# A change to a kernel

A Trainium2 kernel in Tile for eight cores. Each change is traced through the code before it is run; then its result is given, and at the end why.

## The inputs

From the reference program:

~~~python
D_MODEL = 1024
BATCH = 1
SEQ = 512
DEPTH = 1
PLE_DIM = 256
D_FF = 4 * D_MODEL
EPS = 1e-6
RET_HEADS = 4
RET_DK = 128
RET_DV = 256
RET_CHUNK = 128
RET_QK = RET_HEADS * RET_DK
RET_V = RET_HEADS * RET_DV
ATT_PATTERNS = ((128, 1), (512, 4), (2048, 16))
N_GROUPS = len(ATT_PATTERNS)
ATT_HEADS = 4
ATT_HD = 128
ATT_W = ATT_HEADS * ATT_HD
ROPE_THETA = 10000.0
N_BRANCH = 2
IN_SIZES = (RET_QK, RET_QK, RET_V, RET_V,
            N_GROUPS * ATT_W, N_GROUPS * ATT_W, N_GROUPS * ATT_W,
            N_BRANCH * D_MODEL)
D_IN = int(sum(IN_SIZES))
IN_OFFSETS = tuple(int(o) for o in np.cumsum(IN_SIZES)[:-1])
kernel_name = "hybrid_gated_retention_dilated_attn_block"
_drawn_inputs = setup_float32
def setup_float32(seed: int = 0) -> dict:
    key = jax.random.key(0)
    ks = jax.random.split(key, 20)
    f32 = jnp.float32
    def nrm(k, shape, scale):
        return jax.random.normal(k, shape, f32) * scale
    def gain(k, shape):
        return 1.0 + 0.02 * jax.random.normal(k, shape, f32)
    return {
        "x": nrm(ks[0], (BATCH, SEQ, D_MODEL), 1.0),
        "p": nrm(ks[1], (DEPTH, BATCH, SEQ, PLE_DIM), 1.0),
        "w_in": nrm(ks[2], (DEPTH, D_MODEL, D_IN), D_MODEL ** -0.5),
        "b_gate": nrm(ks[3], (DEPTH, N_BRANCH * D_MODEL), 0.01),
        "g_mix": gain(ks[4], (DEPTH, D_MODEL)),
        "q_gain": gain(ks[5], (DEPTH, N_GROUPS, ATT_HD)),
        "k_gain": gain(ks[6], (DEPTH, N_GROUPS, ATT_HD)),
        "ret_gn": gain(ks[7], (DEPTH, RET_V)),
        "w_ret_out": nrm(ks[8], (DEPTH, RET_V, D_MODEL), RET_V ** -0.5),
        "w_att_out": nrm(ks[9], (DEPTH, ATT_W, D_MODEL), ATT_W ** -0.5),
        "w_o": nrm(ks[10], (DEPTH, D_MODEL, D_MODEL), D_MODEL ** -0.5),
        "g_mlp": gain(ks[11], (DEPTH, D_MODEL)),
        "w_up": nrm(ks[12], (DEPTH, D_MODEL, D_FF), D_MODEL ** -0.5),
        "w_down": nrm(ks[13], (DEPTH, D_FF, D_MODEL), D_FF ** -0.5),
        "g_ple": gain(ks[14], (DEPTH, D_MODEL)),
        "w_ple_proj": nrm(ks[15], (DEPTH, PLE_DIM, D_MODEL), PLE_DIM ** -0.5),
        "w_ple_gate": nrm(ks[16], (DEPTH, D_MODEL, D_MODEL), D_MODEL ** -0.5),
    }
def setup_float32(seed=0):
    import zlib
    import numpy as np
    out = dict(_drawn_inputs(seed))
    spreads = {}
    factors = {'b_gate': 28.29,
     'g_mix': 4.202,
     'q_gain': 39.781,
     'k_gain': 39.525,
     'ret_gn': 21.755,
     'g_mlp': 12.223,
     'g_ple': 200.0,
     'p': 8.0,
     'w_ple_proj': 8.0,
     'w_ple_gate': 8.0}
    for name, (base, spread) in spreads.items():
        noise = np.random.default_rng([zlib.crc32(name.encode()), seed]).standard_normal(out[name].shape)
        drawn = base * np.exp(spread * noise) if base else spread * noise
        out[name] = __import__('jax').numpy.asarray(drawn.astype(out[name].dtype))
    for name, factor in factors.items():
        out[name] = (out[name] * factor).astype(out[name].dtype)
    return out
def setup_inputs():
    return {k: jnp.asarray(v).astype(jnp.bfloat16) for k, v in setup_float32(0).items()}
~~~

## The kernel

This version passes the check below.

~~~python
import numpy as np
import concourse.bass as bass
from concourse import mybir
import concourse.tile as tile
BF = mybir.dt.bfloat16
F32 = mybir.dt.float32
A = mybir.ActivationFunctionType
OP = mybir.AluOpType
G8 = [list(range(8))]
EPS = 1e-6
def input_shard_spec():
    eight = ("core_a", "core_b", "hbm")
    return {
        "w_up": (None, None, eight),
        "w_down": (None, eight, None),
    }
def _slots(par):
    return [par, par + 2, 1 - par, 3 - par]
def _tables():
    import ml_dtypes
    bf = ml_dtypes.bfloat16
    t = np.arange(128)
    att_f = 10000.0 ** (-np.arange(0, 128, 2, dtype=np.float32) / 128)
    ret_f = (1.0 / (10000.0 ** np.linspace(0.0, 1.0, 64, dtype=np.float32))).astype(np.float32)
    rope = np.zeros((2, 128, 2, 4, 128), np.float32)
    masks = np.zeros((2, 128, 2, 6, 128), np.float32)
    MI = ((0, 1, 3, 1, 4, 5), (2, 0, 2, 3, 4, 5))
    rmask = np.zeros((2, 128, 4, 128), np.float32)
    gam = np.zeros((8, 128, 6), np.float32)
    x = t[:, None] - t[None, :]
    for par in range(2):
        sl = _slots(par)
        for s, r in enumerate(sl):
            pos = (4 * t + r).astype(np.float32)
            for i, f in enumerate((att_f, ret_f)):
                ang = (pos[:, None] * f[None, :].astype(np.float32)).astype(np.float64)
                c, sn = np.cos(ang), np.sin(ang)
                rope[par, :, i, s] = np.concatenate([c, sn], 1)
        kinds = []
        for delta in (0, -1, 1, 2 * par - 1):
            d = 4 * x + delta
            kinds.append(np.where((d >= 0) & (d <= 128), 0, -1e30))
        kinds.append(np.where(x >= 0, 0, -1e30))
        kinds.append(np.where((x >= 0) & (x % 4 == 0), 0, -1e30))
        for b in range(2):
            for i in range(6):
                masks[par, :, b, i] = kinds[MI[b][i]]
        for i, delta in enumerate((-1, 0, 2 * par - 1, 0)):
            rmask[par, :, i] = (4 * x + delta >= 0).T
        for h in range(4):
            lg = np.log1p(-np.exp2(-5.0 - h))
            for b in range(2):
                gam[2 * h + par, :, b] = np.exp(lg * (4 * t + sl[b]))
            for s in range(4):
                gam[2 * h + par, :, 2 + s] = np.exp(-lg * (4 * t + sl[s])) * 128 ** -0.5
    return (rope.reshape(2, 128, -1), masks.reshape(2, 128, -1).astype(bf),
            rmask.reshape(2, 128, -1).astype(bf), gam)
def kernel(tc, ins, outs):
    nc = tc.nc
    out = outs[0]
    rope_np, mask_np, rmask_np, gam_np = _tables()
    rope_d = nc.inline_tensor(rope_np, name="rope_tab")
    mask_d = nc.inline_tensor(mask_np, name="mask_tab")
    rmask_d = nc.inline_tensor(rmask_np, name="rmask_tab")
    gam_d = nc.inline_tensor(gam_np, name="gam_tab")
    import ml_dtypes
    ident_d = nc.inline_tensor(np.eye(128, dtype=np.float32).astype(ml_dtypes.bfloat16), name="ident_tab")
    pid = nc.sync.partition_id()
    par = nc.sync.snap(pid % 2)
    hd = nc.sync.snap(pid // 2)
    from contextlib import ExitStack
    with ExitStack() as ctx:
        pool = ctx.enter_context(tc.sbuf_pool(name="main", bufs=1))
        wk = ctx.enter_context(tc.sbuf_pool(name="wk", bufs=3))
        psp = ctx.enter_context(tc.psum_pool(name="ps", bufs=1))
        def T(shape, dt, name, tag=None):
            return pool.tile(shape, dt, name=name, tag=tag or name)
        rot_ = {"z": 0, "t": 0}
        def zps(name="z"):
            rot_["z"] = (rot_["z"] + 1) % 4
            return psp.tile([128, 512], F32, name=name, tag="z%d" % rot_["z"], bufs=1)
        def tps(name="tp"):
            rot_["t"] ^= 1
            return psp.tile([128, 8, 128], BF, name=name, tag="tb" if rot_["t"] else "ta", bufs=1)
        def sps(name="s"):
            return psp.tile([128, 1024], F32, name=name, tag="s", bufs=1)
        ld = nc.sync.dma_start
        x = ins["x"][0]
        w_in = ins["w_in"][0].rearrange("(k p) n -> p k n", p=128)
        ident = T([128, 128], BF, "ident")
        nc.scalar.dma_start(out=ident[:], in_=ident_d[:, :])
        nc.scalar.preload_act_table_set("natural_log_exp_and_others")
        vecs = T([26, 128], BF, "vecs")
        nc.scalar.dma_start(out=vecs[0:8, :], in_=ins["g_mix"].rearrange("o (c p) -> (o c) p", p=128))
        nc.scalar.dma_start(out=vecs[8:16, :], in_=ins["g_mlp"].rearrange("o (c p) -> (o c) p", p=128))
        nc.scalar.dma_start(out=vecs[16:24, :], in_=ins["g_ple"].rearrange("o (c p) -> (o c) p", p=128))
        gains = T([128, 2, 3, 128], BF, "gains")
        xall = T([128, 4, 1024], BF, "xall", "R1")
        xs = [xall[:, s, :] for s in range(4)]
        xv = x.rearrange("(t r) d -> t r d", r=4)
        resid = [par, par + 2, 1 - par, 3 - par]
        def ld_x(s):
            ld(out=xs[s], in_=xv[:, bass.ds(resid[s], 1), :].rearrange("t o d -> t (o d)"))
        wQ = T([128, 8, 1024], BF, "wQ", "R2")
        wV = T([128, 8, 384], BF, "wV")
        wRVG = T([128, 8, 512], BF, "wRVG", "R3")
        wG = T([128, 8, 256], BF, "wG")
        def ldw(tile_, j, base, width=128, reg=None):
            reg = hd if reg is None else reg
            ld(out=tile_[:, :, j:j + width], in_=w_in[:, :, bass.ds(reg * width + base, width)])
        AQ, AK, AV, GL = 3072, 4608, 6144, 7680
        rope = T([128, 2, 4, 128], F32, "rope", "R4")
        def ld_rope(i):
            ld(out=rope[:, i].rearrange("p s c -> p (s c)"),
               in_=rope_d[bass.ds(par, 1), :, i * 512:(i + 1) * 512].rearrange("o p f -> p (o f)"))
        gam = T([128, 6], F32, "gam")
        mask = T([128, 2, 6, 128], BF, "mask")
        rm4 = T([128, 4, 128], BF, "rm4")
        gnb = T([128, 256], BF, "gnb")
        bg = ins["b_gate"].rearrange("o (c p) -> (o c) p", p=128)
        ld(out=vecs[24:26, :], in_=bg[bass.ds(pid * 2, 2), :])
        ld_x(0)
        ld_x(1)
        ldw(wQ, 0, AK)
        ld_x(2)
        ld_x(3)
        ldw(wRVG, 0, 1024, 256)
        ld_rope(0)
        for a, nm in ((1, "k_gain"), (0, "q_gain")):
            ld(out=gains[:, a].rearrange("p g c -> p (g c)"),
               in_=ins[nm].rearrange("o g c -> o (g c)").broadcast_to([128, 384]))
        ldw(wQ, 128, AQ)
        ldw(wQ, 256, AQ + 512)
        ldw(wQ, 384, AK + 512)
        ldw(wQ, 512, AQ + 1024)
        ldw(wQ, 640, AK + 1024)
        ldw(wQ, 768, 512)
        ld_rope(1)
        ld(out=gam[:], in_=gam_d[bass.ds(pid, 1), :, :].rearrange("o p f -> p (o f)"))
        ldw(wQ, 896, 0)
        ldw(wV, 0, AV)
        ld(out=mask[:].rearrange("p b m c -> p (b m c)"), in_=mask_d[bass.ds(par, 1), :, :].rearrange("o p f -> p (o f)"))
        ldw(wV, 128, AV + 512)
        ldw(wV, 256, AV + 1024)
        ld(out=rm4[:].rearrange("p m c -> p (m c)"), in_=rmask_d[bass.ds(par, 1), :, :].rearrange("o p f -> p (o f)"))
        ldw(wRVG, 256, 2048, 256)
        ld(out=gnb[:], in_=ins["ret_gn"][0:1, bass.ds(hd * 256, 256)].broadcast_to([128, 256]))
        ldw(wG, 0, GL, 256, pid)
        xo = T([64, 1024], BF, "xo")
        po = T([64, 256], BF, "po")
        ld(out=xo[:], in_=x[bass.ds(pid * 64, 64), :])
        ld(out=po[:], in_=ins["p"][0, 0][bass.ds(pid * 64, 64), :])
        wro = T([128, 8, 1024], BF, "wro")
        wao = T([128, 4, 1024], BF, "wao")
        wo = T([128, 8, 1024], BF, "wo")
        wup = T([128, 8, 512], BF, "wup")
        wdn = T([128, 4, 1024], BF, "wdn")
        def ldbig(tile_, src, n):
            v = src.rearrange("(k p) n -> p k n", p=128)
            for k in range(0, n, 2):
                ld(out=tile_[:, k:k + 2, :], in_=v[:, k:k + 2, :])
        ldbig(wro, ins["w_ret_out"][0], 8)
        ldbig(wao, ins["w_att_out"][0], 4)
        ldbig(wo, ins["w_o"][0], 4)
        epst = T([128, 1], F32, "epst")
        nc.vector.memset(epst[:], EPS)
        fill = T([128, 512], BF, "fill")
        nc.vector.memset(fill[:], 0.0)
        mhalf = T([128, 2], F32, "mhalf")
        nc.vector.memset(mhalf[:], -0.5)
        ones = T([128, 128], BF, "ones")
        nc.vector.memset(ones[:], 1.0)
        onesf = T([128, 128], F32, "onesf")
        nc.vector.memset(onesf[:], 1.0)
        nl128 = T([128, 1], F32, "nl128")
        nc.vector.memset(nl128[:], -float(np.log(128.0)))
        identf = T([128, 128], F32, "identf")
        st = T([128, 64], F32, "st")
        def rsq(dst, src, n):
            nc.scalar.activation(dst, src, A.Ln, scale=1.0 / n, bias=epst[:])
            return nc.scalar.activation(dst, dst, A.Exp, scale=-0.5)
        def warm(n, after=None):
            w = sps("warm")
            with (tc.issue_after(after.ins) if after is not None else ExitStack()):
                for i in range(n):
                    nc.tensor.matmul(w[:, 0:512], fill[:, 0:128], fill[:], start=True, stop=True)
        warm(7)
        gmv = T([128, 26], F32, "gmv")
        gm, vec = gmv[:, 0:8], gmv[:, 8:26]
        hT = T([128, 8, 512], BF, "hT", "R5")
        lnm = T([128, 4], F32, "lnm")
        lnr = T([128, 4], F32, "lnr")
        rho = T([128, 4], F32, "rho")
        rho2 = T([128, 4], F32, "rho2")
        rhoh = T([128, 4], F32, "rhoh")
        gamr = T([128, 6], F32, "gamr")
        ss = T([128, 4, 8], F32, "ss")
        rr = T([128, 4, 8], F32, "rr")
        qkT = T([128, 6, 2, 128], BF, "qkT")
        k0T = T([128, 2, 128], BF, "k0T")
        rT = T([128, 6, 128], BF, "rT")
        v = T([128, 4, 3, 128], BF, "v")
        rv = T([128, 4, 256], BF, "rv")
        sg = T([128, 2, 256], F32, "sg")
        rhob = T([128, 512], F32, "rhob")
        RST = T([128, 4, 256], BF, "RST")
        yo = T([128, 2, 3, 128], BF, "yo")
        my = T([128, 4], F32, "my")
        nb = T([128, 2], F32, "nb")
        send = T([128, 8, 224], BF, "send")
        gain_of = [gains[:, 1, 0, :], gains[:, 0, 0, :], gains[:, 0, 1, :], gains[:, 1, 1, :], gains[:, 0, 2, :], gains[:, 1, 2, :]]
        w2 = lambda ap: ap.rearrange("p (u c) -> p u c", u=2)
        u2 = lambda ap: ap.rearrange("p j (u c) -> p j u c", u=2)
        SC = 128 ** -0.5
        H = {}
        tasks = {}
        def task(eng, name, dur, deps, fn, *args):
            assert name not in tasks, name
            tasks[name] = (eng, dur, deps.split(), lambda: fn(*args))
        def bank(key, tag, shape=(128, 512), dt=F32):
            H[key] = psp.tile(list(shape), dt, name=key, tag=tag, bufs=1)
            return H[key]
        load = dict(x0=3.8, x1=4.6, k0=6.1, x2=6.8, x3=7.6, rv=9.2, ropeA=10.0, gains=10.6, q0=12.0, q1=13.5, k1=14.9, q2=16.4,
                    k2=17.9, rk=19.3, ropeR=20.1, gam=20.2, rq=21.6, va=23.0, mask=23.6, vb=25.1, vc=26.5, rm=26.9, rg=28.5,
                    gn=28.7, gn2=28.8, G=30.4, xo=30.9)
        def f_vt0():
            vt = bank("vt0", "ta", (128, 8, 128), BF)
            nc.tensor.transpose(vt[:, 0, 0:26], vecs[:], ident[0:26, 0:26])
        def f_tx(s):
            tp = bank("tx%d" % s, "tb" if s % 2 else "ta", (128, 8, 128), BF)
            for k in range(8):
                nc.tensor.transpose(tp[:, k, :], xs[s][:, k * 128:(k + 1) * 128], ident[:])
        def f_ev(s):
            nc.vector.tensor_tensor(hT[:, :, s * 128:(s + 1) * 128], H["tx%d" % s][:],
                                    gm.unsqueeze(2).broadcast_to([128, 8, 128]), op=OP.mult)
        def f_sq(s):
            junk = wk.tile([128, 1024], BF, name="junk", tag="junk", bufs=1)
            nc.scalar.activation(junk[:], xs[s], A.Square, accum_out=st[:, s:s + 1])
        def f_rho():
            nc.scalar.activation(lnm[:], st[:, 0:4], A.Ln, scale=1.0 / 1024, bias=epst[:])
            nc.scalar.activation(rho[:], lnm[:], A.Exp, scale=-0.5)
            nc.scalar.activation(rho2[:], lnm[:], A.Exp, scale=-1.0, bias=nl128[:])
        def f_gamr():
            nc.gpsimd.tensor_tensor(gamr[:, 0:2], gam[:, 0:2], rho[:, 0:2], op=OP.mult)
            nc.gpsimd.tensor_tensor(gamr[:, 2:6], gam[:, 2:6], rho[:], op=OP.mult)
        task("PE", "vt0", .1, "", f_vt0)
        task("DVE", "gm", .1, "vt0", lambda: nc.vector.tensor_copy(gmv[:], H["vt0"][:, 0, 0:26]))
        for s in range(4):
            task("PE", "tx%d" % s, .5, "x%d %s" % (s, "gm" if s == 0 else "" if s == 1 else "ev%d" % (s - 2)), f_tx, s)
            task("DVE", "ev%d" % s, 1.15, "tx%d gm" % s, f_ev, s)
            task("ACT", "sq%d" % s, 1.06, "x%d" % s, f_sq, s)
        task("ACT", "rho", .5, "sq0 sq1 sq2 sq3", f_rho)
        task("POOL", "lnr", .2, "rho", lambda: nc.gpsimd.tensor_scalar_mul(lnr[:], lnm[:], -0.5))
        task("POOL", "rhoh", .2, "rho", lambda: nc.gpsimd.tensor_scalar_mul(rhoh[:], rho[:], 0.5))
        task("POOL", "gamr", .35, "rho gam", f_gamr)
        task("POOL", "identf", .25, "", lambda: nc.gpsimd.tensor_copy(identf[:], ident[:]))
        def f_mm(key, tag, shape, zc, s, w, c0, n):
            z = H[key] if key in H else bank(key, tag, shape)
            for k in range(8):
                nc.tensor.matmul(z[:, zc:zc + n], hT[:, k, s * 128:(s + 1) * 128], w[:, k, c0:c0 + n],
                                 start=(k == 0), stop=(k == 7))
        def zmm(name, key, tag, zc, s, ld_name, w, c0, n, deps="", shape=(128, 512)):
            task("PE", name, .53 * n / 128, "ev%d %s %s" % (s, ld_name, deps), f_mm, key, tag, shape, zc, s, w, c0, n)
        zmm("k0_2", "K23", "z2", 0, 2, "k0", wQ, 0, 128)
        zmm("k0_3", "K23", "z2", 128, 3, "k0", wQ, 0, 128, "k0_2")
        for s in range(2):
            a, t = "A%d" % s, "z%d" % s
            zmm("k0_%d" % s, a, t, 0, s, "k0", wQ, 0, 128)
            zmm("q0_%d" % s, a, t, 128, s, "q0", wQ, 128, 128, "k0_%d" % s)
            zmm("q1_%d" % s, a, t, 256, s, "q1", wQ, 256, 128, "q0_%d" % s)
            a, t = "A%d" % (s + 2), "z%d" % (3 - s)
            zmm("k1_%d" % s, a, t, 0, s, "k1", wQ, 384, 128, "" if s == 0 else "st_K23")
            zmm("q2_%d" % s, a, t, 128, s, "q2", wQ, 512, 128, "k1_%d" % s)
            zmm("k2_%d" % s, a, t, 256, s, "k2", wQ, 640, 128, "q2_%d" % s)
        for s in (2, 3, 0, 1):
            zmm("rv_%d" % s, "RV", "s", s * 256, s, "rv", wRVG, 0, 256, "rv_2" if s != 2 else "", (128, 1024))
        def f_rvout(s):
            nc.scalar.activation(rv[:, s, :], H["RV"][:, s * 256:s * 256 + 256], A.Copy, scale=rho[:, s:s + 1])
        for s in range(4):
            o = s ^ 1
            task("ACT", "rvo%d" % s, .37, "rv_%d rv_%d rho" % (s, o), f_rvout, s)
        for s in (0, 1, 2, 3):
            zmm("rk_%d" % s, "R", "s", s * 128, s, "rk", wQ, 768, 128, "rvo0 rvo1 rvo2 rvo3" if s == 0 else "rk_0", (128, 1024))
        for s in (0, 1):
            zmm("rq_%d" % s, "R", "s", 512 + s * 128, s, "rq", wQ, 896, 128, "rk_0", (128, 1024))
        for s in (0, 1):
            a, t = "V%d" % s, "z%d" % s
            zmm("va_%d" % s, a, t, 0, s, "va", wV, 0, 128, "st_A%d" % s)
            zmm("va_%d" % (s + 2), a, t, 384, s + 2, "va", wV, 0, 128, "va_%d" % s)
            zmm("vb_%d" % s, a, t, 128, s, "vb", wV, 128, 128, "va_%d" % s)
            zmm("vc_%d" % s, a, t, 256, s, "vc", wV, 256, 128, "vb_%d" % s)
        def f_vout(s):
            z = H["V%d" % (s % 2)]
            c, n = (0, 3) if s < 2 else (384, 1)
            nc.scalar.activation(v[:, s, 0:n, :].rearrange("p g c -> p (g c)"), z[:, c:c + n * 128], A.Copy, scale=rho[:, s:s + 1])
        for s in range(4):
            task("ACT", "vo%d" % s, .47 if s < 2 else .26, "vc_%d va_%d rho" % (s % 2, s % 2 + 2), f_vout, s)
        last = {}
        def group(key, parts, zdeps, tag, tdep, outs_):
            n = len(parts)
            def sq():
                for i, (s, j) in enumerate(parts):
                    junk = wk.tile([128, 128], BF, name="junk2", tag="junk", bufs=1)
                    nc.scalar.activation(junk[:], H[key][:, i * 128:(i + 1) * 128], A.Square, accum_out=ss[:, s, j:j + 1])
            def rs():
                segs = [(parts[0][0], parts[0][1], n)] if n == 3 else [(s, j, 1) for s, j in parts]
                for s, j, m in segs:
                    c = rr[:, s, j:j + m]
                    nc.scalar.activation(c, ss[:, s, j:j + m], A.Ln, scale=rho2[:, s:s + 1], bias=epst[:])
                for s, j, m in segs:
                    c = rr[:, s, j:j + m]
                    last["norm"] = nc.scalar.activation(c, c, A.Exp, scale=-0.5, bias=lnr[:, s:s + 1])
            def stt():
                qn = H["qn" + key] = wk.tile([128, 3, 128], F32, name="qn", bufs=2)
                for i, (s, j) in enumerate(parts):
                    nc.vector.scalar_tensor_tensor(qn[:, i, :], H[key][:, i * 128:(i + 1) * 128], rr[:, s, j:j + 1], gain_of[j],
                                                   op0=OP.mult, op1=OP.mult)
            if n == 3:
                s = parts[0][0]
                tab = lambda c: rope[:, 0, s, c:c + 64].unsqueeze(1).unsqueeze(1).broadcast_to([128, n, 2, 64])
            else:
                tab = lambda c: rope[:, 0, 2:4, c:c + 64].unsqueeze(2).broadcast_to([128, 2, 2, 64])
            def t12():
                for nm, c in (("t1", 0), ("t2", 64)):
                    t = H[nm + key] = wk.tile([128, 3, 128], F32, name=nm, bufs=2)
                    nc.vector.tensor_tensor(u2(t[:, 0:n, :]), u2(H["qn" + key][:, 0:n, :]), tab(c), op=OP.mult)
            def rot():
                t1, t2 = H["t1" + key], H["t2" + key]
                qk = H["qk" + key] = wk.tile([128, 3, 128], BF, name="qk", bufs=2)
                nc.gpsimd.tensor_tensor(qk[:, 0:n, 0:64], t1[:, 0:n, 0:64], t2[:, 0:n, 64:128], op=OP.subtract)
                nc.gpsimd.tensor_tensor(qk[:, 0:n, 64:128], t1[:, 0:n, 64:128], t2[:, 0:n, 0:64], op=OP.add)
            def tr():
                tp = bank("tr" + key, tag, (128, 8, 128), BF)
                for i in range(n):
                    nc.tensor.transpose(tp[:, i, :], H["qk" + key][:, i, :], ident[:])
            def ev():
                nc.scalar.copy(outs_, H["tr" + key][:, 0:n, :])
            task("ACT", "sq_" + key, .26 * n, zdeps, sq)
            task("ACT", "rs_" + key, .47 if n == 3 else .9, "lnr rho sq_" + key, rs)
            task("DVE", "st_" + key, .265 * n + .12, "gains rs_" + key, stt)
            task("DVE", "t12_" + key, .31 * n + .1, "ropeA st_" + key, t12)
            task("POOL", "rot_" + key, .36 * n + .1, "t12_" + key, rot)
            task("PE", "tr_" + key, .067 * n, "rot_%s %s" % (key, tdep), tr)
            task("ACT", "ev_" + key, .37, "tr_" + key, ev)
        group("K23", [(2, 0), (3, 0)], "k0_2 k0_3", "ta", "ev2", k0T[:])
        group("A0", [(0, 0), (0, 1), (0, 2)], "q1_0", "tb", "ev3", qkT[:, 0:3, 0, :])
        group("A1", [(1, 0), (1, 1), (1, 2)], "q1_1", "ta", "ev_K23", qkT[:, 0:3, 1, :])
        group("A2", [(0, 3), (0, 4), (0, 5)], "k2_0", "tb", "ev_A0", qkT[:, 3:6, 0, :])
        group("A3", [(1, 3), (1, 4), (1, 5)], "k2_1", "ta", "ev_A1", qkT[:, 3:6, 1, :])
        def f_table():
            last["table"] = nc.scalar.preload_act_table_set("exp_and_others")
        task("ACT", "table", 1.3, "rs_K23 rs_A0 rs_A1 rs_A2 rs_A3", f_table)
        def f_rst(i):
            s, g = (i, 2 + i) if i < 4 else (i - 4, i - 4)
            if "t1R" not in H:
                H["t1R"] = wk.tile([128, 6, 128], F32, name="t1R", bufs=1)
                H["t2R"] = wk.tile([128, 6, 128], F32, name="t2R", bufs=1)
            zz = w2(H["R"][:, i * 128:(i + 1) * 128])
            for nm, c in (("t1R", 0), ("t2R", 64)):
                nc.vector.scalar_tensor_tensor(w2(H[nm][:, i, :]), zz, gamr[:, g:g + 1],
                                               rope[:, 1, s, c:c + 64].unsqueeze(1).broadcast_to([128, 2, 64]), op0=OP.mult, op1=OP.mult)
        def f_rrot(a, b):
            t1, t2 = H["t1R"], H["t2R"]
            if "qkR" not in H:
                H["qkR"] = wk.tile([128, 6, 128], BF, name="qkR", bufs=1)
            qk = H["qkR"]
            nc.gpsimd.tensor_tensor(qk[:, a:b, 0:64], t1[:, a:b, 0:64], t2[:, a:b, 64:128], op=OP.subtract)
            nc.gpsimd.tensor_tensor(qk[:, a:b, 64:128], t1[:, a:b, 64:128], t2[:, a:b, 0:64], op=OP.add)
        def f_rtr():
            tp = bank("trR", "tb", (128, 8, 128), BF)
            for i in range(6):
                nc.tensor.transpose(tp[:, i, :], H["qkR"][:, i, :], ident[:])
        for i in range(6):
            task("DVE", "rst%d" % i, .55, "gamr ropeR " + ("rk_0 rk_1 rk_2 rk_3" if i < 4 else "rq_0 rq_1"), f_rst, i)
        task("POOL", "rrotk", 1.4, "rst0 rst1 rst2 rst3", f_rrot, 0, 4)
        task("POOL", "rrotq", .8, "rst4 rst5", f_rrot, 4, 6)
        task("PE", "trR", .4, "rrotk rrotq ev_A2", f_rtr)
        task("ACT", "ev_R", .7, "trR", lambda: nc.scalar.copy(rT[:], H["trR"][:, 0:6, :]))
        def f_RS(h):
            RS = bank("RS%d" % h, "z%d" % (2 + h))
            for i in range(2):
                nc.tensor.matmul(RS[:, i * 256:(i + 1) * 256], rT[:, 2 * h + i, :], rT[:, 4:6, :].rearrange("p b t -> p (b t)"),
                                 start=True, stop=True)
        rmk = [rm4[:, 1:2, :].broadcast_to([128, 2, 128]), rm4[:, 0:2, :], rm4[:, 2:4, :], rm4[:, 0:3:2, :]]
        def f_RST(s):
            nc.vector.tensor_tensor(RST[:, s, :].rearrange("p (b q) -> p b q", b=2),
                                    H["RS%d" % (s // 2)][:, (s % 2) * 256:(s % 2) * 256 + 256].rearrange("p (b q) -> p b q", b=2),
                                    rmk[s], op=OP.mult)
        task("PE", "RS0", .27, "ev_R st_A3", f_RS, 0)
        task("PE", "RS1", .27, "ev_R st_A2", f_RS, 1)
        for s in range(4):
            task("DVE", "RST%d" % s, .36, "rm RS%d" % (s // 2), f_RST, s)
        def f_y():
            y = bank("y", "z3")
            for b in range(2):
                for s in range(4):
                    nc.tensor.matmul(y[:, b * 256:(b + 1) * 256], RST[:, s, b * 128:(b + 1) * 128], rv[:, s, :], start=(s == 0), stop=(s == 3))
        def f_ysq():
            for b in range(2):
                junk = wk.tile([128, 256], BF, name="junk3", tag="junk", bufs=1)
                nc.scalar.activation(junk[:], H["y"][:, b * 256:(b + 1) * 256], A.Square, accum_out=my[:, b:b + 1])
        def f_yr():
            nc.gpsimd.tensor_scalar(my[:, 2:4], my[:, 0:2], 1.0 / 256, EPS, op0=OP.mult, op1=OP.add)
            nc.gpsimd.tensor_tensor(my[:, 2:4], my[:, 2:4], mhalf[:], op=OP.pow)
            nc.gpsimd.tensor_tensor(my[:, 2:4], my[:, 2:4], rhoh[:, 0:2], op=OP.mult)
        def f_yo(b):
            nc.vector.scalar_tensor_tensor(yo[:, b, 1:3, :].rearrange("p f c -> p (f c)"), H["y"][:, b * 256:(b + 1) * 256],
                                           my[:, 2 + b:3 + b], sg[:, b, :], op0=OP.mult, op1=OP.mult)
        task("PE", "y", 1.06, "RST0 RST1 RST2 RST3 rvo0 rvo1 rvo2 rvo3", f_y)
        task("ACT", "ysq", .74, "y", f_ysq)
        task("POOL", "yr", 1.15, "ysq rhoh", f_yr)
        for b in range(2):
            task("DVE", "yo%d" % b, .42, "yr sg%d" % b, f_yo, b)
        for s in range(2):
            zmm("rg_%d" % s, "RG", "z0", s * 256, s, "rg", wRVG, 256, 256, "vo0 vo2 %s" % ("rg_0" if s else ""))
        def f_th(s):
            H["e%d" % s] = wk.tile([128, 256], F32, name="e", bufs=2)
            nc.scalar.activation(H["e%d" % s][:], H["RG"][:, s * 256:(s + 1) * 256], A.Tanh, scale=rhoh[:, s:s + 1])
        def f_si(s):
            e = H["e%d" % s]
            nc.vector.scalar_tensor_tensor(e[:], e[:], 1.0, H["RG"][:, s * 256:(s + 1) * 256], op0=OP.add, op1=OP.mult)
        for s in range(2):
            task("ACT", "th%d" % s, .37, "rg_0 rg_1 rhoh table", f_th, s)
            task("DVE", "si%d" % s, .35, "th%d" % s, f_si, s)
            task("POOL", "sg%d" % s, .65, "gn si%d" % s, lambda s: nc.gpsimd.tensor_tensor(sg[:, s, :], H["e%d" % s][:], gnb[:], op=OP.mult), s)
        def f_S(b):
            S = bank("S%d" % b, "s", (128, 1024))
            blocks = [(qkT[:, 1, b, :], (qkT[:, 0, 0, :], qkT[:, 0, 1, :], k0T[:, 0, :], k0T[:, 1, :])[s]) for s in range(4)]
            blocks.append((qkT[:, 2, b, :], qkT[:, 3, b, :]))
            blocks.append((qkT[:, 4, b, :], qkT[:, 5, b, :]))
            for i, (q, k) in enumerate(blocks):
                nc.tensor.matmul(S[:, i * 128:(i + 1) * 128], q, k, start=True, stop=True)
        def f_add(b):
            Sm = H["Sm%d" % b] = wk.tile([128, 768], F32, name="Sm", tag="t%dR" % (b + 1), bufs=1)
            nc.vector.tensor_tensor(Sm[:], H["S%d" % b][:, 0:768], mask[:, b].rearrange("p i c -> p (i c)"), op=OP.add)
        def f_max(b):
            m = H["m%d" % b] = wk.tile([128, 4], F32, name="m", bufs=2)
            nc.vector.tensor_reduce(m[:, 0:1], H["Sm%d" % b][:], axis=mybir.AxisListType.X, op=OP.max)
            nc.vector.tensor_scalar_mul(m[:, 1:2], m[:, 0:1], -SC)
        def f_exp(b):
            P = H["P%d" % b] = wk.tile([128, 768], BF, name="P", bufs=2)
            m = H["m%d" % b]
            nc.scalar.activation(P[:], H["Sm%d" % b][:], A.Exp, bias=m[:, 1:2], scale=SC, accum_out=m[:, 2:3])
        def f_rcp(b):
            m = H["m%d" % b]
            nc.vector.reciprocal(m[:, 3:4], m[:, 2:3])
        def f_pt(b):
            tp = bank("pt%d" % b, "ta" if b == 0 else "tb", (128, 8, 128), BF)
            for i in range(6):
                nc.tensor.transpose(tp[:, i, :], H["P%d" % b][:, i * 128:(i + 1) * 128], ident[:])
        def f_ptc(b):
            H["PT%d" % b] = wk.tile([128, 6, 128], BF, name="PT", bufs=2)
            nc.vector.tensor_copy(H["PT%d" % b][:], H["pt%d" % b][:, 0:6, :])
        def f_pv(b):
            o = bank("o%d" % b, "z2")
            vs = [v[:, s, 0, :] for s in range(4)] + [v[:, b, 1, :], v[:, b, 2, :]]
            for i in range(6):
                nc.tensor.matmul(o[:, 0:128], H["PT%d" % b][:, i, :], vs[i], start=(i == 0), stop=(i == 5))
        def f_oo(b):
            nc.scalar.activation(yo[:, b, 0, :], H["o%d" % b][:, 0:128], A.Copy, scale=H["m%d" % b][:, 3:4])
        for b in range(2):
            task("PE", "S%d" % b, .4, "ev_K23 ev_A0 ev_A1 ev_A%d %s" % (2 + b, "rst0 rst1 rst2 rst3 rst4 rst5" if b == 0 else "add0"), f_S, b)
            task("DVE", "add%d" % b, .87, "mask S%d rrotk rrotq" % b, f_add, b)
            task("DVE", "max%d" % b, 1.0, "add%d" % b, f_max, b)
            task("ACT", "exp%d" % b, .9, "table max%d" % b, f_exp, b)
            task("DVE", "rcp%d" % b, .08, "exp%d" % b, f_rcp, b)
            task("PE", "pt%d" % b, .4, "exp%d %s" % (b, "ev_A3" if b == 0 else "ev_R"), f_pt, b)
            task("DVE", "ptc%d" % b, .47, "pt%d" % b, f_ptc, b)
            task("PE", "pv%d" % b, .4, "ptc%d vo0 vo1 vo2 vo3 %s" % (b, "RST0 RST1" if b == 0 else "oo0"), f_pv, b)
            task("ACT", "oo%d" % b, .26, "pv%d rcp%d" % (b, b), f_oo, b)
        def f_dg(s):
            H["dg%d" % s] = wk.tile([128, 128], F32, name="dg", bufs=2)
            nc.gpsimd.tensor_scalar_mul(H["dg%d" % s][:], identf[:], rho[:, s:s + 1])
        def f_rps(s):
            z = H["rps"] if s else bank("rps", "z1")
            nc.tensor.matmul(z[:, s * 128:(s + 1) * 128], onesf[:], H["dg%d" % s][:], start=True, stop=True)
        for s in range(4):
            task("POOL", "dg%d" % s, .58, "identf rho " + ("" if s < 2 else "rps%d" % (s - 2)), f_dg, s)
            task("PE", "rps%d" % s, .27, "dg%d vo1 vo3 %s" % (s, "rps0" if s else ""), f_rps, s)
        task("ACT", "rhob", .5, "rps0 rps1 rps2 rps3", lambda: nc.scalar.copy(rhob[:], H["rps"][:]))
        task("POOL", "nb", .2, "gm", lambda: nc.gpsimd.tensor_scalar_mul(nb[:], vec[:, 16:18], 0.5))
        parts = {"a": (0, 0, 512), "b": (1, 0, 256), "c": (1, 256, 256)}
        def f_gmm(nm, tag, shape):
            g, t0, n = parts[nm]
            z = bank("G" + nm, tag, shape)
            for k in range(8):
                nc.tensor.matmul(z[:, 0:n], wG[:, k, g * 128:(g + 1) * 128], hT[:, k, t0:t0 + n], start=(k == 0), stop=(k == 7))
        def f_gx(nm):
            g, t0, n = parts[nm]
            e = H["eg" + nm] = wk.tile([128, 512], F32, name="eg", tag="big", bufs=3)
            nc.vector.tensor_tensor(e[:, 0:n], H["G" + nm][:, 0:n], rhob[:, t0:t0 + n], op=OP.mult)
        def f_gt(nm):
            g, t0, n = parts[nm]
            e = H["eg" + nm]
            last["tanh"] = nc.scalar.activation(e[:, 0:n], e[:, 0:n], A.Tanh, scale=0.5, bias=nb[:, g:g + 1])
        def f_gs(nm):
            g, t0, n = parts[nm]
            o = 96 + 64 * g + t0 // 8
            nc.vector.tensor_scalar(
                send[:, :, o:o + n // 8].rearrange("p S (s t) -> p s S t", t=16),
                H["eg" + nm][:, 0:n].rearrange("p (s S t) -> p s S t", S=8, t=16), 0.5, 0.5, op0=OP.mult, op1=OP.add)
        for nm, tag, shape, dep in (("a", "z1", (128, 512), "rhob"), ("b", "s", (128, 1024), "add1"), ("c", "z0", (128, 512), "si0 si1")):
            n = parts[nm][2] / 512
            task("PE", "G" + nm, 2.1 * n, "G ev0 ev1 ev2 ev3 " + dep, f_gmm, nm, tag, shape)
            task("DVE", "gx" + nm, .07 + .54 * n, "G%s rhob" % nm, f_gx, nm)
            task("ACT", "gt" + nm, .2 + .42 * n, "gx%s nb table" % nm, f_gt, nm)
            task("DVE", "gs" + nm, .07 + .27 * n, "gt" + nm, f_gs, nm)
        def f_pk(nm, tag, parts):
            tp = bank(nm, tag, (128, 8, 128), BF)
            for i, (b, f) in enumerate(parts):
                last["tr"] = nc.tensor.transpose(tp[:, i, :], yo[:, b, f, :], ident[:])
        def f_pc(nm, f0, n):
            nf = n // 2
            for b in range(2):
                nc.vector.tensor_copy(
                    send[:, :, f0 * 32:(f0 + nf) * 32].rearrange("p S (f b t) -> p b f S t", b=2, t=16)[:, b],
                    H[nm][:, b * nf:(b + 1) * nf, :].rearrange("p f (S t) -> p f S t", t=16))
        task("PE", "pko", .14, "oo0 oo1 ptc0", f_pk, "pko", "ta", [(0, 0), (1, 0)])
        task("DVE", "pco", .3, "pko", f_pc, "pko", 0, 2)
        task("PE", "pky", .27, "yo0 yo1 ptc1", f_pk, "pky", "tb", [(0, 1), (0, 2), (1, 1), (1, 2)])
        task("DVE", "pcy", .42, "pky", f_pc, "pky", 1, 4)
        xoT = T([128, 8, 64], BF, "xoT")
        poT = T([128, 2, 64], BF, "poT")
        def f_own(nm, src, n, tag):
            tp = bank(nm, tag, (128, 8, 128), BF)
            for k in range(n):
                nc.tensor.transpose(tp[:, k, 0:64], src[:, k * 128:(k + 1) * 128], ident[0:64, 0:64])
        task("PE", "xot", .27, "xo pco gsa gsb gsc", f_own, "xot", xo, 8, "ta")
        task("DVE", "xotc", .34, "xot", lambda: nc.vector.tensor_copy(xoT[:], H["xot"][:, :, 0:64]))
        task("PE", "pot", .07, "xo pcy gsa gsb gsc", f_own, "pot", po, 2, "tb")
        task("DVE", "potc", .15, "pot", lambda: nc.vector.tensor_copy(poT[:], H["pot"][:, 0:2, 0:64]))
        succ = {n: [] for n in tasks}
        for n, t in tasks.items():
            for d in t[2]:
                if d not in load:
                    succ[d].append(n)
        prio = {}
        def tail(n):
            if n not in prio:
                prio[n] = max([tasks[m][1] + tail(m) + .15 for m in succ[n]] or [0])
            return prio[n]
        free = dict(PE=3.0, DVE=1.0, ACT=2.0, POOL=1.0)
        end = dict(load)
        todo = {n: t for n, t in tasks.items()}
        order = []
        while todo:
            cand = []
            for n, (eng, dur, deps, fn) in todo.items():
                if all(d in end for d in deps):
                    lat = [end[d] + (0 if d in load else .2 if tasks[d][0] == "PE" else .06 if tasks[d][0] == eng else .15) for d in deps]
                    cand.append((max([free[eng]] + lat), n))
            t0, n0 = min(cand)
            eng = tasks[n0][0]
            n = max((tail(m), m) for t, m in cand if tasks[m][0] == eng and t <= t0 + .05)[1]
            t = max(t for t, m in cand if m == n)
            end[n] = free[eng] = t + tasks[n][1]
            order.append((t, n))
            del todo[n]
        if 0:
            print("\n".join("%6.2f %s %s" % (t, tasks[n][0], n) for t, n in order))
        ET = mybir.EngineType
        with tc.manual_schedule(engines={ET.PE, ET.DVE, ET.Activation, ET.Pool}):
            for _, n in order:
                tasks[n][3]()
        warm(9, last["tr"])
        rc = T([128, 8, 224], BF, "rc")
        with tc.collective(replica_groups=G8, shared_outs=[rc[:]], sems=1) as cc:
            (sem,) = cc.sems
            n = cc.remote_dma_broadcast_einops(rc[:], send[:], remote_sem=sem, rearrange="R p S f -> S p R f")
            cc.wait_inc(sem, n, acquire=[rc[:]])
        wpg = T([128, 8, 1024], BF, "wpg", "R2")
        wpp = T([128, 2, 1024], BF, "wpp")
        def late(tile_, src, a, b, on):
            nc.gpsimd.tensor_copy(tile_[:, a:b, 0:1], on.unsqueeze(2).broadcast_to([128, b - a, 1]))
            v_ = src.rearrange("(k p) n -> p k n", p=128)
            for k in range(a, b, 2):
                ld(out=tile_[:, k:k + 2, :], in_=v_[:, k:k + 2, :])
        late(wo, ins["w_o"][0], 4, 8, send[:, 0, 0:1])
        late(wup, ins["w_up"][0], 0, 2, rc[:, 0, 0:1])
        x1 = T([128, 8, 64], F32, "x1")
        mix = T([128, 8, 64], BF, "mix")
        ta = T([128, 8, 64], F32, "ta")
        tb = T([128, 8, 64], F32, "tb", "RST")
        sq1 = T([128, 8, 64], BF, "sq1")
        x1g = T([128, 8, 64], BF, "x1g")
        E2 = ((0, 2), (2, 4), (4, 8))
        r2 = T([128, 64], F32, "r2")
        pjs = T([128, 512], F32, "pjs", "rhob")
        def rhs(h, f):
            return rc[:, 2 * h:2 * h + 2, f * 32:(f + 1) * 32]
        def gated(dst, ps, g, R0, R1):
            n = R1 - R0
            gv = rc[:, 4 * g + R0:4 * g + R1, 96:224].rearrange("p R (j q) -> p R j q", j=2)
            d4 = dst[:, 2 * R0:2 * R1, :].rearrange("p (R j) q -> p R j q", j=2)
            p4 = ps[:, 0:n * 128].rearrange("p (R j q) -> p R j q", j=2, q=64)
            nc.vector.tensor_tensor(d4[:, 0::2], p4[:, 0::2], gv[:, 0::2], op=OP.mult)
            for hf in range(2):
                nc.vector.tensor_tensor(d4[:, 1::2, :, hf * 32:hf * 32 + 32], p4[:, 1::2, :, hf * 32:hf * 32 + 32],
                                        gv[:, 1::2, :, (1 - hf) * 32:(1 - hf) * 32 + 32], op=OP.mult)
        nat = lambda ap: ap.rearrange("p (a b t) -> p t b a", a=2, b=2)
        flat = lambda ap: ap.rearrange("p c t -> p (c t)")
        with tc.manual_schedule(engines={ET.PE, ET.DVE, ET.Activation}):
            ab = bank("ab", "z0")
            rb = [bank("rb0", "z1"), bank("rb1", "z2")]
            for ct in range(8):
                for k in range(4):
                    nc.tensor.matmul(ab[:, ct * 64:(ct + 1) * 64], wao[:, k, ct * 128:(ct + 1) * 128], rhs(k, 0), start=(k == 0), stop=(k == 3))
            gated(tb, ab, 1, 0, 4)
            for h in range(2):
                for c in range(4):
                    ct = 4 * h + c
                    for k in range(8):
                        nc.tensor.matmul(rb[h][:, c * 64:(c + 1) * 64], wro[:, k, ct * 128:(ct + 1) * 128], rhs(k // 2, 1 + k % 2),
                                         start=(k == 0), stop=(k == 7))
                gated(ta, rb[h], 0, 2 * h, 2 * h + 2)
                nc.vector.tensor_tensor(mix[:, 4 * h:4 * h + 4], ta[:, 4 * h:4 * h + 4], tb[:, 4 * h:4 * h + 4], op=OP.add)
            wop = [bank("wop0", "z3"), bank("wop1", "z0"), bank("wop2", "s", (128, 1024))]
            for h, (c0, c1) in enumerate(E2):
                nc.tensor.matmul(wop[h][:, 0:(c1 - c0) * 64], ident[:], flat(xoT[:, c0:c1, :]), start=True, stop=False)
            for kh in range(2):
                for h, (c0, c1) in enumerate(E2):
                    for k in range(4 * kh, 4 * kh + 4):
                        for ct in range(c0, c1):
                            nc.tensor.matmul(wop[h][:, (ct - c0) * 64:(ct - c0 + 1) * 64], wo[:, k, ct * 128:(ct + 1) * 128], nat(mix[:, k, :]),
                                             start=False, stop=(k == 7 and ct == c1 - 1))
            for h, (c0, c1) in enumerate(E2):
                n = c1 - c0
                nc.vector.tensor_tensor(x1g[:, c0:c1], wop[h][:, 0:n * 64].rearrange("p (c t) -> p c t", t=64),
                                        vec[:, c0:c1].unsqueeze(2).broadcast_to([128, n, 64]), op=OP.mult)
                nc.scalar.activation(flat(sq1[:, c0:c1, :]), wop[h][:, 0:n * 64], A.Square)
            for h, (c0, c1) in enumerate(E2):
                nc.scalar.copy(flat(x1[:, c0:c1, :]), wop[h][:, 0:(c1 - c0) * 64])
        xga = T([128, 8, 8, 64], BF, "xga", "R1")
        def xgp(c0, c1):
            return xga[:, c0:c1].rearrange("p c r t -> p (c r t)").rearrange("p (r f) -> p r f", r=8)
        with tc.collective(replica_groups=G8, shared_outs=[xga[:]], sems=len(E2)) as cc:
            ns = [cc.remote_dma_broadcast_einops(xgp(c0, c1), flat(x1g[:, c0:c1]), remote_sem=cc.sems[h], repeat="R p f -> S p R f")
                  for h, (c0, c1) in enumerate(E2)]
            for h, (c0, c1) in enumerate(E2):
                cc.wait_inc(cc.sems[h], ns[h], acquire=[xgp(c0, c1)])
        late(wup, ins["w_up"][0], 2, 8, x1g[:, 0, 0:1])
        landed = xga[:, 7, 7, 63:64]
        late(wdn, ins["w_down"][0], 0, 4, landed)
        late(wpp, ins["w_ple_proj"][0], 0, 2, landed)
        late(wpg, ins["w_ple_gate"][0], 0, 8, landed)
        E3 = ((0, 2), (2, 4), (4, 6), (6, 7), (7, 8))
        u = T([128, 4, 512], BF, "u")
        dsa = T([128, 4096], BF, "dsa", "R4")
        dra = T([128, 4096], BF, "dra", "R3")
        def piece(t, i):
            c0, c1 = E3[i]
            return t[:, c0 * 512:c1 * 512].rearrange("p (r f) -> p r f", r=8)
        x2 = T([128, 8, 64], F32, "x2", "sg")
        sq2 = T([128, 8, 64], BF, "sq2")
        x2g = T([128, 8, 64], BF, "x2g")
        rp = T([128, 2], F32, "rp")
        eg = T([128, 512], F32, "egp", "ta")
        ob = T([128, 2, 256], BF, "ob")
        with tc.manual_schedule(engines={ET.PE, ET.DVE, ET.Activation}):
            def warm_mm(n):
                for i in range(n):
                    nc.tensor.matmul(w[:], fill[:, 0:128], fill[:], start=True, stop=True)
            w = bank("w", "ta")
            warm_mm(4)
            sp = bank("sp", "z0")
            for k in range(8):
                nc.tensor.matmul(sp[:, 0:64], ones[:], sq1[:, k, :], start=(k == 0), stop=(k == 7))
            nc.vector.tensor_scalar(r2[:], sp[:, 0:64], 1.0 / 1024, EPS, op0=OP.mult, op1=OP.add)
            nc.vector.reciprocal(r2[:], r2[:])
            warm_mm(3)
            up = [bank("up%d" % f, "z%d" % f) for f in range(4)]
            def xrow(k):
                c0, c1 = next(e for e in E2 if e[0] <= k < e[1])
                return xgp(c0, c1).rearrange("p r (c t) -> p r c t", t=64)[:, :, k - c0, :]
            def up_mm(f, k):
                nc.tensor.matmul(up[f][:], wup[:, k, f * 128:(f + 1) * 128], xrow(k), start=(k == 0), stop=(k == 7))
            for k in range(4):
                for f in range(4):
                    up_mm(f, k)
            for f in range(4):
                for k in range(4, 8):
                    up_mm(f, k)
                rl = wk.tile([128, 512], F32, name="rl", tag="big", bufs=3)
                nc.scalar.activation(rl[:], up[f][:], A.Relu)
                nc.vector.tensor_tensor(u[:, f, :], rl[:], up[f][:], op=OP.mult)
            dn = {}
            def dn_mm(ct, k):
                if k == 0:
                    tag = ("ta", "tb", "s", "z0", "z1", "z2", "z3", "ta")[ct]
                    dn[ct] = bank("dn%d" % ct, tag, (128, 1024) if tag == "s" else (128, 512))
                nc.tensor.matmul(dn[ct][:, 0:512], wdn[:, k, ct * 128:(ct + 1) * 128], u[:, k, :], start=(k == 0), stop=(k == 3))
            def dn_out(ct):
                i, (c0, c1) = next((i, e) for i, e in enumerate(E3) if e[0] <= ct < e[1])
                dst = piece(dsa, i).rearrange("p r (c t) -> p r c t", t=64)[:, :, ct - c0, :]
                src = dn[ct][:, 0:512].rearrange("p (S t) -> p S t", t=64)
                if ct < 6:
                    (nc.vector.tensor_copy if ct % 2 else nc.scalar.copy)(dst, src)
                else:
                    nc.scalar.copy(dst[:, 0:4], src[:, 0:4])
                    nc.vector.tensor_copy(dst[:, 4:8], src[:, 4:8])
            def dsum_mm(i, nm, tag):
                c0, c1 = E3[i]
                if nm not in H:
                    H[nm] = bank(nm, tag, (128, 1024) if tag == "s" else (128, 512))
                    H[nm + "c"] = c0
                o = (c0 - H[nm + "c"]) * 64
                n = (c1 - c0) * 64
                for r in range(8):
                    nc.tensor.matmul(H[nm][:, o:o + n], ident[:], piece(dra, i)[:, r, :], start=(r == 0), stop=(r == 7))
            def dsum_out(nm, c1):
                c0 = H[nm + "c"]
                n = c1 - c0
                t = wk.tile([128, 2, 64], F32, name="tmp", bufs=2)
                nc.vector.tensor_tensor(t[:, 0:n], H[nm][:, 0:n * 64].rearrange("p (c t) -> p c t", t=64),
                                        r2[:].unsqueeze(1).broadcast_to([128, n, 64]), op=OP.mult)
                nc.vector.tensor_tensor(x2[:, c0:c1, :], t[:, 0:n], x1[:, c0:c1, :], op=OP.add)
                nc.scalar.activation(sq2[:, c0:c1, :], x2[:, c0:c1, :], A.Square)
                nc.vector.tensor_tensor(x2g[:, c0:c1, :], x2[:, c0:c1, :], vec[:, 8 + c0:8 + c1].unsqueeze(2).broadcast_to([128, n, 64]), op=OP.mult)
            for ct in range(3):
                for k in range(3):
                    dn_mm(ct, k)
            with tc.collective(replica_groups=G8, shared_outs=[dra[:]], sems=len(E3)) as cc:
                for ct in range(8):
                    if ct == 7:
                        dsum_mm(0, "d0", "tb")
                        dsum_out("d0", 2)
                        dsum_mm(1, "d1", "s")
                        dsum_out("d1", 4)
                    for k in range(3 if ct < 3 else 0, 4):
                        dn_mm(ct, k)
                    dn_out(ct)
                    for i, (c0, c1) in enumerate(E3):
                        if c1 == ct + 1:
                            n = cc.remote_dma_broadcast_einops(piece(dra, i), piece(dsa, i), remote_sem=cc.sems[i], rearrange="R p S f -> S p R f")
                            cc.wait_inc(cc.sems[i], n, acquire=[piece(dra, i)])
            pj = bank("pj", "z3")
            for hf in range(2):
                for k in range(2):
                    nc.tensor.matmul(pj[hf * 64:(hf + 1) * 64, :], poT[:, k, :], wpp[:, k, hf * 512:(hf + 1) * 512],
                                     start=(k == 0), stop=(k == 1), tile_position=(0, hf * 64))
            nc.scalar.activation(pjs[:], pj[:], A.Copy, scale=0.5)
            gp = bank("gp", "z0")
            tpf = bank("tpf", "z1")
            sc = bank("sc", "z2")
            def rest(c0, c1):
                for k in range(c0, c1):
                    for hf in range(2):
                        nc.tensor.matmul(sc[hf * 64:(hf + 1) * 64, 0:1], sq2[:, k, :], ones[:, 0:1], start=(k == 0), stop=(k == 7),
                                         tile_position=(0, hf * 64))
                for k in range(c0, c1):
                    for hf in range(2):
                        nc.tensor.matmul(gp[hf * 64:(hf + 1) * 64, :], x2g[:, k, :], wpg[:, k, hf * 512:(hf + 1) * 512],
                                         start=(k == 0), stop=(k == 7), tile_position=(0, hf * 64))
                for k in range(c0, c1):
                    hf, c = k // 4, k % 4
                    nc.tensor.transpose(tpf[hf * 64:(hf + 1) * 64, c * 128:(c + 1) * 128], x2[:, k, :], identf[:],
                                        tile_position=(0, hf * 64))
            dsum_mm(2, "d2", "tb")
            dsum_out("d2", 6)
            rest(0, 2)
            rest(2, 4)
            dsum_mm(3, "d3", "s")
            dsum_mm(4, "d3", "s")
            dsum_out("d3", 8)
            rest(4, 6)
            rest(6, 8)
            nc.vector.tensor_scalar(rp[:, 0:1], sc[:, 0:1], 4.0 / 1024, 4 * EPS, op0=OP.mult, op1=OP.add)
            nc.gpsimd.tensor_tensor(rp[:, 1:2], rp[:, 0:1], mhalf[:, 0:1], op=OP.pow)
            for h in range(2):
                c = slice(h * 256, h * 256 + 256)
                nc.scalar.activation(eg[:, c], gp[:, c], A.Tanh, scale=rp[:, 1:2])
            for h in range(2):
                c = slice(h * 256, h * 256 + 256)
                nc.vector.scalar_tensor_tensor(eg[:, c], eg[:, c], 1.0, pjs[:, c], op0=OP.add, op1=OP.mult)
                nc.vector.tensor_tensor(ob[:, h], eg[:, c], tpf[:, c], op=OP.add)
        oall = T([128, 2, 8, 256], BF, "oall", "R5")
        with tc.collective(replica_groups=G8, shared_outs=[oall[:]], sems=2) as cc:
            ns = [cc.remote_dma_broadcast_einops(oall[:, h], ob[:, h], remote_sem=cc.sems[h], repeat="R p f -> S p R f") for h in range(2)]
            for h in range(2):
                cc.wait_inc(cc.sems[h], ns[h], acquire=[oall[:, h]])
        ov = out[0].rearrange("(R t) d -> t R d", t=64)
        for h in range(2):
            for hf in range(2):
                (nc.sync if hf else nc.scalar).dma_start(out=ov[:, :, hf * 512 + h * 256:hf * 512 + h * 256 + 256],
                                                         in_=oall[hf * 64:hf * 64 + 64, h])
~~~

## The check

Each version is built for the chip and then run in the instruction-level simulator with its race detector on. The run must end, and the outputs must be finite and agree with the reference within bounds. A version can fail by a data race, a semaphore race, a deadlock, NaN or inf, wrong values, a read of memory that it has not written, or a refusal by the build. The simulator fills memory that was never written with NaN and refuses most reads of bytes that still belong to an earlier tile. Tile gives a tile its slot at its first write; tiles of one tag take their slots in the order in which the code first writes them, while other ready work may be reordered; a deadlock over slots is found when the kernel is built. The race detector takes semaphore waits and drains, with what follows from them, as order. Queue order serves between TensorE's matmuls and transposes, except in the row-tile case below; on another engine it does not order a compute instruction's write after an earlier compute instruction's read, whatever the distance. It also counts as data races, when nothing orders them, two engines on one PSUM bank and 32-partition quadrant, reads included; two matmuls from different row tiles of one tiling mode into one bank and quadrant; and two Pool instructions in which different Q7 cores both read or both write the same 16 partitions, the cores being counted from each operand's start partition. A wait on an engine's compute instruction covers its earlier compute instructions. Most reads of SBUF or PSUM bytes last written under another tensor's name are refused, padding included.

## Change 1, to the kernel above

~~~diff
--- before.py
+++ after.py
@@ -2,6 +2,7 @@
 import concourse.bass as bass
 from concourse import mybir
 import concourse.tile as tile
+from concourse.replica_groups import get_cc_xor_peer_info
 BF = mybir.dt.bfloat16
 F32 = mybir.dt.float32
 A = mybir.ActivationFunctionType
@@ -655,7 +656,7 @@
         x2g = T([128, 8, 64], BF, "x2g")
         rp = T([128, 2], F32, "rp")
         eg = T([128, 512], F32, "egp", "ta")
-        ob = T([128, 2, 256], BF, "ob")
+        oall = T([128, 2, 8, 256], BF, "oall", "R5")
         with tc.manual_schedule(engines={ET.PE, ET.DVE, ET.Activation}):
             def warm_mm(n):
                 for i in range(n):
@@ -772,12 +773,22 @@
             for h in range(2):
                 c = slice(h * 256, h * 256 + 256)
                 nc.vector.scalar_tensor_tensor(eg[:, c], eg[:, c], 1.0, pjs[:, c], op0=OP.add, op1=OP.mult)
-                nc.vector.tensor_tensor(ob[:, h], eg[:, c], tpf[:, c], op=OP.add)
-        oall = T([128, 2, 8, 256], BF, "oall", "R5")
-        with tc.collective(replica_groups=G8, shared_outs=[oall[:]], sems=2) as cc:
-            ns = [cc.remote_dma_broadcast_einops(oall[:, h], ob[:, h], remote_sem=cc.sems[h], repeat="R p f -> S p R f") for h in range(2)]
-            for h in range(2):
-                cc.wait_inc(cc.sems[h], ns[h], acquire=[oall[:, h]])
+                nc.vector.tensor_tensor(oall[:, h, 0], eg[:, c], tpf[:, c], op=OP.add)
+        oc = ((0, 256), (256, 512))
+        with tc.collective(replica_groups=G8, shared_outs=[oall[:]], sems=len(oc)) as cc:
+            for arm in tc.SwitchCoreId([ET.Pool]):
+                rank = arm.logical % 8
+                if rank:
+                    to = get_cc_xor_peer_info(arm.logical, rank, node_id_4=arm.node_id_4)
+                    for h in range(len(oc)):
+                        cc.remote_dma(oall[:, h, rank], oall[:, h, 0], remote_sem=cc.sems[h], pid=to.peer_pid,
+                                      routing_id=to.peer_routing_id, dma_engine_mask=to.peer_dma_mask)
+                else:
+                    cc.wait_entry_barrier(synchronizes=[oall[:]])
+                    cores = [get_cc_xor_peer_info(arm.logical + r, r, node_id_4=arm.node_id_4) for r in range(1, 8)]
+                    n = sum(bin(c.peer_dma_mask).count("1") for c in cores)
+                    for h in range(len(oc)):
+                        cc.wait_inc(cc.sems[h], n, acquire=[oall[:, h]])
         ov = out[0].rearrange("(R t) d -> t R d", t=64)
         for h in range(2):
             for hf in range(2):
~~~

### Trace

1. The diff, hunk by hunk.
 - Import: adds `get_cc_xor_peer_info`.
 - Tiles: drops `ob` ([128, 2, 256] BF, 1024 bytes a partition) and moves `oall = T([128, 2, 8, 256], BF, "oall", "R5")` ahead of the last manual schedule. Tag R5, formerly `hT`, keeps its one slot.
 - Last DVE add: writes `oall[:, h, 0]` instead of `ob[:, h]`.
 - Collective: two broadcasts with a wait on every core become a `tc.SwitchCoreId([ET.Pool])`. Arms with nonzero `rank` issue two `cc.remote_dma` calls. The arm with `rank` 0 runs `wait_entry_barrier` and two `cc.wait_inc`.
 - The four output DMAs are unchanged. They read `oall[hf * 64:hf * 64 + 64, h]` on every core.

2. Space and the slot of `oall`. `hT` is 8 x 512 x 2 = 8192 bytes a partition, and `oall` is 2 x 8 x 256 x 2 = 8192 bytes, so the R5 slot fits exactly. Removing `ob` frees 1024 bytes. A slot goes to a tile at its first write, which is now the DVE add `nc.vector.tensor_tensor(oall[:, h, 0], eg[:, c], tpf[:, c], op=OP.add)` at the end of the last manual schedule. Could that write wait on an `hT` reader that itself needs the write? The last readers of `hT` are the `f_gmm` matmuls of the first schedule, whose results feed `send` and everything later. They come long before, so the slot wait is satisfied and no cycle forms.

3. Legality of the moved DVE operand. The output is `oall[:, h, 0]`, shape [128, 256], BF in SBUF, with unit step. `eg[:, c]` is SBUF F32 [128, 256] and `tpf[:, c]` is PSUM F32 [128, 256]. That is one PSUM input, and the Trainium skill's page on PSUM allows VectorE at most one tensor input from there. The destination starts at byte h x 4096, a multiple of 2. Shape and space agree with the removed line, which wrote `ob[:, h]` of [128, 256].

4. Which core sends where. `rank = arm.logical % 8`; the arm calls `get_cc_xor_peer_info(arm.logical, rank, ...)`. By its name the second argument is an XOR distance, so within the group of eight:
 - rank 1: 1 ^ 1 = 0;
 - rank 4: 4 ^ 4 = 0;
 - rank 7: 7 ^ 7 = 0.

 Every nonzero rank therefore has core 0 as its one peer. For h = 0 it sends `oall[:, 0, 0]` to `oall[:, 0, rank]`, and for h = 1 `oall[:, 1, 0]` to `oall[:, 1, rank]`. This is a gather to core 0, where the old code used `repeat="R p f -> S p R f"` to put all eight slices on all eight cores.

5. Core 0's slots. Slot 0 is written by its own DVE add, and slots 1 to 7 by ranks 1 to 7, once each for each h. Order in `R` therefore matches `t R d` in `ov`: slot r holds rows 64r to 64r + 63. Do two writers share a slot? No: the index is `rank`, distinct for each sender. Core 0's data would be complete and in the right places.

6. Core 0's waits. `cores` lists r = 1 to 7 with `get_cc_xor_peer_info(arm.logical + r, r, ...)`, the same call that each sender makes. `n` sums the set bits of the seven `peer_dma_mask` values. Each semaphore `cc.sems[h]` receives one transfer from each of seven ranks, and both waits use the same n. Whether a remote DMA increments by exactly one for each mask bit is not among the printed lines. The two sides use the same masks, and separate semaphores for h = 0 and h = 1 keep the streams apart. No mismatch follows from the printed lines.

7. Can a peer's write land on core 0 while `hT` still occupies the slot? Core 0 runs `cc.wait_entry_barrier(synchronizes=[oall[:]])` inside the collective, which names the whole shared tile. The builder's handling of the senders' side is not printed. The `hT` readers on core 0 precede its contributions to the earlier exchanges, and the senders depend on those exchanges. The old contents are therefore finished with by then.

8. The waits removed. In the old code every core ran `cc.wait_inc(cc.sems[h], ns[h], acquire=[oall[:, h]])`, and every core received eight slices. The new waits stand only under `else`, for `rank` 0. What do ranks 1 to 7 hold in `oall` when the output DMAs come? Rank 3 by hand:
 - `oall[:, 0, 0]` and `oall[:, 1, 0]`: written by its DVE adds;
 - `oall[:, 0, 1]` to `oall[:, 0, 7]`: no local instruction writes them, and no core addresses a remote write to core 3, since every destination is core 0;
 - `oall[:, 1, 1]` to `oall[:, 1, 7]`: the same.

 Seven of eight slots in each half are unwritten under the name `oall`.

9. What those bytes held before. In the R5 slot, h = 0 slot 1 is bytes 512 to 1023 of a partition, and slot 7 is bytes 3584 to 4095. `hT[:, k, ...]` covers all 8192 bytes, written by `f_ev(s)` for s = 0 to 3 over `hT[:, :, s * 128:(s + 1) * 128]`. The bytes of slots 1 to 7 on rank 3 were thus last written under the name `hT`, and no later tile with tag R5 comes between.

10. Is the read confined to core 0? The closing loop is outside the switch:
 `for h in range(2): for hf in range(2): (nc.sync if hf else nc.scalar).dma_start(out=ov[...], in_=oall[hf * 64:hf * 64 + 64, h])`.
 `oall[0:64, 0]` is [64, 8, 256], all eight slots. There is no condition on the core, and the queues are SP and ACT while the switch names only `ET.Pool`. Ranks 1 to 7 therefore issue all four DMAs. The first (h = 0, hf = 0) reads slots 0 to 7 of partitions 0 to 63, of which only slot 0 is new. By the terms of the check, most reads of bytes last written under another tensor's name are refused. `shared_outs=[oall[:]]` names a range but moves no data to these cores.

11. Could another fault come earlier? The DVE adds, the transfers and core 0's waits hold up in steps 3 to 7. Slot 0 on a sender is read both by its remote DMA and by the output DMA, and two reads of SBUF by DMAs conflict with nothing. If the read were not refused, ranks 1 to 7 would store finite `hT` values in 7/8 of the rows they write. That is wrong data on those cores, though core 0's copy would be right.

12. Weighing. The stale read on ranks 1 to 7 is certain on every schedule, since no instruction ever fills those slots there. It comes at the first output DMA, before any comparison of values. Wrong values rank second, reached only if the reads were let through. A pass would need the non-root cores' reads to go unexamined and only core 0's output to count. The forecast is a refusal of a read of another tile's bytes.

Verdict before the run: it reads memory that it has not written, or goes out of bounds (chance of passing: 12 in 100).

### Result

The version read memory that it had not written, or went out of bounds.

~~~text
concourse.bass_interp.WorkerFailure: Worker process crashed during simulation: 2 (exit code 1), 3 (exit code 1), 4 (exit code 1), 5 (exit code 1), 6 (exit code 1), 7 (exit code 1), 8 (exit code 1)
Worker 2 raised RuntimeError: Attempt to read data for sbuf tensor oall_1145 (id: 138) accessed memory that's potentially conflicting with
- hT_190 (line 78, id: 35)
(The other workers' errors are in this exception's `raised`, and on stderr.)
~~~

## Why change 1 failed

Another version passed the same check. Against the failing version (the hunks that bear on the fault; 2 others are left out):

~~~diff
--- before.py
+++ after.py
@@ -774,23 +774,22 @@
                 c = slice(h * 256, h * 256 + 256)
                 nc.vector.scalar_tensor_tensor(eg[:, c], eg[:, c], 1.0, pjs[:, c], op0=OP.add, op1=OP.mult)
                 nc.vector.tensor_tensor(oall[:, h, 0], eg[:, c], tpf[:, c], op=OP.add)
-        oc = ((0, 256), (256, 512))
-        with tc.collective(replica_groups=G8, shared_outs=[oall[:]], sems=len(oc)) as cc:
-            for arm in tc.SwitchCoreId([ET.Pool]):
+        ov = out[0].rearrange("(R t) d -> t R d", t=64)
+        with tc.collective(replica_groups=G8, shared_outs=[oall[:, :, 1:8]], sems=2) as cc:
+            for arm in tc.SwitchCoreId([ET.Pool, ET.SP, ET.Activation]):
                 rank = arm.logical % 8
                 if rank:
                     to = get_cc_xor_peer_info(arm.logical, rank, node_id_4=arm.node_id_4)
-                    for h in range(len(oc)):
+                    for h in range(2):
                         cc.remote_dma(oall[:, h, rank], oall[:, h, 0], remote_sem=cc.sems[h], pid=to.peer_pid,
                                       routing_id=to.peer_routing_id, dma_engine_mask=to.peer_dma_mask)
                 else:
-                    cc.wait_entry_barrier(synchronizes=[oall[:]])
+                    cc.wait_entry_barrier(synchronizes=[oall[:, :, 1:8]])
                     cores = [get_cc_xor_peer_info(arm.logical + r, r, node_id_4=arm.node_id_4) for r in range(1, 8)]
                     n = sum(bin(c.peer_dma_mask).count("1") for c in cores)
-                    for h in range(len(oc)):
-                        cc.wait_inc(cc.sems[h], n, acquire=[oall[:, h]])
-        ov = out[0].rearrange("(R t) d -> t R d", t=64)
-        for h in range(2):
-            for hf in range(2):
-                (nc.sync if hf else nc.scalar).dma_start(out=ov[:, :, hf * 512 + h * 256:hf * 512 + h * 256 + 256],
-                                                         in_=oall[hf * 64:hf * 64 + 64, h])
+                    for h in range(2):
+                        cc.wait_inc(cc.sems[h], n, acquire=[oall[:, h, 1:8]])
+                        for hf in range(2):
+                            eng = nc.sync if hf else nc.scalar
+                            eng.dma_start(out=ov[:, :, hf * 512 + h * 256:hf * 512 + h * 256 + 256],
+                                          in_=oall[hf * 64:hf * 64 + 64, h])
~~~

Ranks 1 to 7 read slots of `oall` that nothing fills there. Each sends `oall[:, h, 0]` to `oall[:, h, rank]` on the XOR peer, and rank ^ rank = 0, so every push goes to core 0. On a sender only the DVE add writes `oall`, and only slot 0. The closing loop stands after the switch, so all cores run `in_=oall[hf * 64:hf * 64 + 64, h]`, covering slots 0 to 7. In the R5 slot, slots 1 to 7 still hold bytes that `f_ev` wrote as `hT`; the message names `oall` against `hT`. Seven workers crashed, 2 to 8, likely ranks 1 to 7.

The `wait_inc` under `else` does not supply that data. It is a declaration, and after the join a dependent waits for the largest announced count, padded on the other arms; padding moves no bytes.

The deciding rule, that most reads of bytes last written under another tensor's name are refused, these output DMAs' reads among them, comes from the check and the message.

The repair moves the output DMAs under `else` and adds `ET.SP, ET.Activation` to the switch, so senders no longer issue those reads. That cures the fault. On a chip the senders would store old `hT` data to `out`; whether that spoils the result depends on whether `out` is shared between cores, which is not printed (not run).

The trace in hindsight. Steps 8 to 10 decided it: every push goes to core 0, slots 1 to 7 keep `hT` bytes (512 to 4095 for h = 0, 4608 to 8191 for h = 1), and the reading loop is outside the switch. Step 6 left open whether increments match mask bits; the passing version keeps that sum and passes in the simulator, which supports it there. Step 7 rested on unprinted sender handling; this failure does not test it, and the passing version narrows the range to `1:8`. Step 11's second fault, wrong data stored by ranks 1 to 7, was not run and is absent from the passing version, where only rank 0 stores.

To carry over. When an all-core broadcast becomes a gather to one core, check that each later read of the received slots stands in that core's arm, since a wait padded at the join brings no data to the others.
